# Transformer layers with adaptive norms, rotary attention and gated feed-forward blocks

A Trainium2 kernel in raw Bass, and a series of changes to it. Each change is traced through the code, then its result is given.

The kernel runs four gated feed-forward blocks, two attention mixers with output projections, a key/value projection and a final norm, all on `x` held in SBUF. SP streams weights through two `w_raw` slots, ACT, DVE and GpSimd split fp32 operands into a high and a low part, and PE multiplies them in passes that accumulate in `ps`. In a mixer, the projections of group `g` are interleaved with the sixteen attention steps of group `a = g - 1`: scores, negated maximum, exponential, transpose, weighting by V, scaling. Each pair of heads is then transposed into `ot_ps` and copied into a block of `att`. All order between engines comes from counted semaphores, whose targets in a mixer are mostly computed from the group, step and layer.

## The inputs

The reference program's inputs, by name, type and shape:

~~~text
x: float32 [1, 512, 1024]
c: float32 [1, 1024]
ada_w: float32 [2, 1024, 9216]
ada_b: float32 [2, 9216]
norm_g: float32 [2, 3, 1024]
ffn_w_gate: float32 [2, 2, 1024, 2816]
ffn_w_up: float32 [2, 2, 1024, 2816]
ffn_w_down: float32 [2, 2, 2816, 1024]
moba_w_qkv: float32 [1, 1024, 3072]
moba_w_o: float32 [1, 1024, 1024]
kv_ada_w: float32 [1024, 2048]
kv_ada_b: float32 [2048]
kv_norm_g: float32 [1024]
kv_w: float32 [1024, 6144]
dil_w_q: float32 [1, 1024, 3072]
dil_w_o: float32 [1, 1024, 1024]
final_g: float32 [1024]
~~~

## The kernel

This version passes the check below. Parts that the changes do not touch are left out, as marked.

~~~python
from contextlib import ExitStack
import numpy as np
import concourse.bass as bass
from concourse import mybir
F32 = mybir.dt.float32
F32R = mybir.dt.float32r
BF16 = mybir.dt.bfloat16
ALU = mybir.AluOpType
ACT = mybir.ActivationFunctionType
P = 128
D = 1024
S = 512
F = 2816
HEADS = 16
HD = 64
EPS = 1e-6
KT = D // P
FT = F // P
TT = S // P
G = HEADS // 4
HALF = HD // 2
NB = 3
UNIT = 1024
PAIR = 256
DOWN_KS = (4, 4, 4, 4, 4, 2)
FULL_KS = (4, 4)
ADA_W = 1024
MASKED = -1e30
FAR = 3e38
FFN_UNITS = 2 * FT + 4 * len(DOWN_KS)
PHASES = (("ffn0", FFN_UNITS), ("mixA", 24), ("woA", 8), ("ffn1", FFN_UNITS), ("kv", 48),
# ... lines 32 to 38 left out
UNITS = _u
ADA_IN_FFN = {0: (2, 7), 1: (9, 5), 2: (14, 6), 3: (20, 0)}
SUB_BLOCK = (0, 3, 6, 11, 14, 17)
KV_BLOCK = 9
ADA_BLOCKS = 20
GAIN_KV, GAIN_FINAL = 6, 7
ROUND = {"ffn0": 0, "mixA": 1, "ffn1": 2, "kv": 3, "mixB": 4, "ffn3": 5, "final": 6}
PRE, STEPS = 8, 16
IN_STEPS = 12
def build(nc, x_t, c_col, ada, ada_bias, gains, gate_up, down, mixa_w, kv_w, mixb_w, cos_t, sin_t,
          mask_a, mask_b, ident_in, out):
    with ExitStack() as ctx:
        def sem(name):
            return ctx.enter_context(nc.semaphore(name))
        def sb(stack, name, shape, dt=F32):
            return stack.enter_context(nc.sbuf_tensor(name, shape, dt))
# ... lines 55 to 81 left out
        with ExitStack() as mixer_space:
            cos = sb(mixer_space, "cos", [P, S])
            sin = sb(mixer_space, "sin", [P, S])
            rotated = sb(mixer_space, "rotated", [P, 2, S])
            v_out = sb(mixer_space, "v_out", [P, 4, TT, HD])
            q_raw = sb(mixer_space, "q_raw", [P, NB, S])
            k_raw = sb(mixer_space, "k_raw", [P, NB, S])
            v_raw = sb(mixer_space, "v_raw", [P, NB, TT, HD])
            q_st = sb(mixer_space, "q_st", [P, 2, NB, S], F32R)
            k_hi = sb(mixer_space, "k_hi", [P, 2, NB, S], F32R)
            k_lo = sb(mixer_space, "k_lo", [P, 2, NB, S], F32R)
            v_hi = sb(mixer_space, "v_hi", [P, 2, NB, TT, HD], F32R)
            v_lo = sb(mixer_space, "v_lo", [P, 2, NB, TT, HD], F32R)
            probs = sb(mixer_space, "probs", [P, 2, 6 * P])
            pt_hi = sb(mixer_space, "pt_hi", [P, 6 * P], F32R)
            pt_lo = sb(mixer_space, "pt_lo", [P, 6 * P], F32R)
            o_rows = sb(mixer_space, "o_rows", [P, TT, 4 * HD])
            att = sb(mixer_space, "att", [P, KT, S])
            m_a = sb(mixer_space, "m_a", [P, TT * P], BF16)
            m_b = sb(mixer_space, "m_b", [P, TT, 6 * P], BF16)
            negmax = sb(mixer_space, "negmax", [P, 2])
            denom = sb(mixer_space, "denom", [P, 4])
            rdenom = sb(mixer_space, "rdenom", [P, 2])
        ps = ctx.enter_context(nc.psum_tensor("ps", [P, 8, 512], F32))
        flat = ps[:].rearrange("p b n -> p (b n)")
        rb = ps[:, 4, :]
        stat = ps[:, 5, 0:TT]
        ada_ps = ps[:, 5, 8:8 + KT]
        scores = flat[:, 4 * 512:4 * 512 + 6 * P]
        pt_ps = flat[:, 6 * 512:6 * 512 + 6 * P]
        o_ps = ps[:, 5, 256:256 + HD]
        ot_ps = ps[:, 6, :]
        def scratch(name, shape):
            return nc.dram_tensor(name, shape, F32, kind="Internal").ap()
        dram_q = {"A": scratch("qa", (G, 1, 2, P, S)), "B": scratch("qb", (G, NB, 2, P, S))}
        dram_k = {"A": scratch("ka", (G, 1, 2, P, S)), "B": scratch("kb", (G, NB, 2, P, S))}
        dram_v = {"A": scratch("va", (G, 1, 4, P, TT * HD)), "B": scratch("vb", (G, NB, 4, P, TT * HD))}
        w_landed = [sem("w_landed0"), sem("w_landed1")]
        w_hi_done = sem("w_hi_done")
        w_lo_done = sem("w_lo_done")
        unit_used = sem("unit_used")
        pair_free = sem("pair_free")
        consts_in, x_in, tables_in = sem("consts_in"), sem("x_in"), sem("tables_in")
        c_ready, setup = sem("c_ready"), sem("setup")
        ada_landed = [sem("ada_landed0"), sem("ada_landed1")]
        ada_added = sem("ada_added")
        ada_summed = sem("ada_summed")
        mod_ready = sem("mod_ready")
        col_ready = sem("col_ready")
        silu_done, act_hi_done, act_lo_done = sem("silu_done"), sem("act_hi_done"), sem("act_lo_done")
        x_first = sem("x_first")
        sq_done, sum_done = sem("sq_done"), sem("sum_done")
        stat_done, rms_done, rinv_done = sem("stat_done"), sem("rms_done"), sem("rinv_done")
        diag_done, rb_done = sem("diag_done"), sem("rb_done")
        xar_done, h_hi_done, h_lo_done = sem("xar_done"), sem("h_hi_done"), sem("h_lo_done")
        rope_done = sem("rope_done")
        v_out_done = sem("v_out_done")
        q_stored, k_stored, v_stored = sem("q_stored"), sem("k_stored"), sem("v_stored")
        q_landed, k_landed, v_landed = sem("q_landed"), sem("k_landed"), sem("v_landed")
        prep_hi, prep_lo = sem("prep_hi"), sem("prep_lo")
        s_done, negmax_done, exp_done = sem("s_done"), sem("negmax_done"), sem("exp_done")
        t_done, pt_hi_done, pt_lo_done = sem("t_done"), sem("pt_hi_done"), sem("pt_lo_done")
        pv_done, rd_done, o_done = sem("pv_done"), sem("rd_done"), sem("o_done")
        ot_done = sem("ot_done")
        att_done = sem("att_done")
        y_done, out_stored = sem("y_done"), sem("out_stored")
        carrier = sem("carrier")
        def classes(ap):
            return ap.rearrange("p (c l) -> p c l", c=4)
        def by_class(ap):
            return ap.rearrange("p (l c) -> p c l", c=4)
        def h_count(name):
            order = ("ffn0", "mixA", "woA", "ffn1", "kv", "ffn2", "mixB", "woB", "ffn3")
            return KT * order.index(name)
        def rope_before(name):
            return {"mixA": 0, "kv": 16, "mixB": 40}[name]
        def w_dma(sp, u, slot, src, first=False):
            if not first:
                sp.wait_ge(w_lo_done, u - 1)
            n = src.shape[1]
            sp.dma_start(w_raw[:, slot, 0:n], src).then_inc(w_landed[slot], 16)
        def w_split_hi(act, u, slot, n=UNIT, first=False):
            act.wait_ge(w_landed[slot], u * 8 - slot * 8 + 16)
            if not first:
                act.wait_ge(unit_used, u - 1)
            nc.scalar.copy(w_hi[:, slot, 0:n], w_raw[:, slot, 0:n]).then_inc(w_hi_done, 1)
        def w_split_lo(dve, u, slot, n=UNIT):
            dve.wait_ge(w_hi_done, u + 1)
            nc.vector.tensor_tensor(w_lo[:, slot, 0:n], w_raw[:, slot, 0:n],
                                    w_hi[:, slot, 0:n].bitcast(F32), ALU.subtract).then_inc(w_lo_done, 1)
        def three_passes(out_ap, l_hi, l_lo, r_hi, r_lo, start, stop, skip=False):
            nc.tensor.matmul(out_ap, l_hi, r_hi, start=start, stop=False, skip_group_check=skip)
            nc.tensor.matmul(out_ap, l_hi, r_lo, start=False, stop=False, skip_group_check=skip)
            return nc.tensor.matmul(out_ap, l_lo, r_hi, start=False, stop=stop, skip_group_check=skip)
        def pe_k_tile(bank, slot, k4, in_hi, in_lo, k, last_k):
            for j in range(2):
                cols = slice(k4 * PAIR + j * P, k4 * PAIR + (j + 1) * P)
                mm = three_passes(ps[:, bank + j, :], w_hi[:, slot, cols], w_lo[:, slot, cols],
                                  in_hi[:, k, :], in_lo[:, k, :], k == 0, k == last_k)
            return mm
        def pe_k_tile_v(bank, slot, k4, k, last_k):
            cols = slice(k4 * PAIR, (k4 + 1) * PAIR)
            for t in range(TT):
                o = ps[:, bank + t // 2, (t % 2) * PAIR:(t % 2 + 1) * PAIR]
                tokens = slice(t * P, (t + 1) * P)
                mm = three_passes(o, h_hi[:, k, tokens], h_lo[:, k, tokens],
                                  w_hi[:, slot, cols], w_lo[:, slot, cols],
                                  k == 0 and t % 2 == 0, k == last_k, skip=True)
            return mm
        def pe_stats(pe, r):
# ... lines 192 to 222 left out
            def h_ready(pe, k):
                pe.wait_ge(h_lo_done, h0 + k + 1)
            def body(i, with_ada):
                for b in range(2):
                    pe_pair(pe, i * 4 + u0 + 2 * b, i * 2 + p0 + b, 2 * b, FULL_KS, h_hi, h_lo,
                            h_ready if b == 0 else None)
                if with_ada:
                    pe_ada_sum(pe, i + block0)
# ... lines 231 to 235 left out
            def act_ready(pe, k):
                if k in (0, FT - 2, FT - 1):
                    pe.wait_ge(act_lo_done, FT * f + max(k + 1, FT - 2))
            pe_residual(pe, u0 + 2 * FT, p0 + FT, DOWN_KS, act_hi, act_lo, act_ready)
        def pe_residual(pe, u0, p0, ks, in_hi, in_lo, ready):
            with pe.Fori(0, 2) as i:
                for b in range(2):
                    pe_pair(pe, i * (2 * len(ks)) + u0 + len(ks) * b, i * 2 + p0 + b, 2 * b, ks,
                            in_hi, in_lo, ready if b == 0 else None)
        def pe_wo(pe, name):
            h0 = h_count(name)
            def h_ready(pe, k):
                pe.wait_ge(h_lo_done, h0 + k + 1)
            pe_residual(pe, UNIT0[name], PAIR0[name], FULL_KS, h_hi, h_lo, h_ready)
        def pe_kv(pe):
            u0, p0, h0 = UNIT0["kv"], PAIR0["kv"], h_count("kv")
            def h_ready(pe, k):
                pe.wait_ge(h_lo_done, h0 + k + 1)
# ... lines 254 to 262 left out
        def pe_mixer(pe, name):
            layer = name[-1]
            is_a = layer == "A"
            nb = 1 if is_a else NB
            u0, p0, h0 = UNIT0[name], PAIR0[name], h_count(name)
            st0, hd0 = (0, 0) if is_a else (STEPS * G, HEADS)
            def tiles(s):
                return s % 4 + 1 if is_a else 6
            def substep(g, n):
                pair, k = n // KT, n % KT
                unit, bank = n // 4, 2 * (pair % 2)
                if n % 4 == 0:
                    pe.wait_ge(w_lo_done, g * 6 + u0 + unit + 1)
                if k == 0:
                    pe.wait_ge(pair_free, g * 3 + p0 + pair + (2 if pair == 0 else 1))
                if n < KT:
                    pe.wait_ge(h_lo_done, h0 + k + 1)
                if is_a and pair == 2:
                    mm = pe_k_tile_v(bank, unit % 2, k % 4, k, KT - 1)
                else:
                    mm = pe_k_tile(bank, unit % 2, k % 4, h_hi, h_lo, k, KT - 1)
                if n % 4 == 3:
                    mm.then_inc(unit_used, 1)
            def score(a, s):
                sl, i = (s // 4) % 2, s % 4
                if i == 0:
                    pe.wait_ge(prep_lo, a * 12 + 3 * (hd0 + s // 4) + 2)
                if s >= 1:
                    pe.wait_ge(negmax_done, a * STEPS + st0 + s)
                if not is_a and s >= 3:
                    pe.wait_ge(o_done, a * STEPS + st0 + s - 2)
                tile, past = slice(i * P, (i + 1) * P), slice(0, (i + 1) * P)
                if is_a:
                    qs = [q_st[:, sl, 0, tile]]
                    keys = [(k_hi[:, sl, 0, past], k_lo[:, sl, 0, past], scores[:, past])]
                else:
                    keys = [(k_hi[:, sl, 0, :], k_lo[:, sl, 0, :], scores[:, 0:4 * P])]
                    for b in (1, 2):
                        keys.append((k_hi[:, sl, b, tile], k_lo[:, sl, b, tile],
                                     scores[:, (3 + b) * P:(4 + b) * P]))
                    qs = [q_st[:, sl, b, tile] for b in range(NB)]
                for q, (kh, kl, o) in zip(qs, keys):
                    nc.tensor.matmul(o, q, kh, start=True, stop=False)
                    mm = nc.tensor.matmul(o, q, kl, start=False, stop=True)
                mm.then_inc(s_done, 1)
            def transpose_p(a, s):
                st = a * STEPS + st0 + s
                pe.wait_ge(exp_done, st + 1)
                if s >= 1:
                    pe.wait_ge(pt_lo_done, st)
                if s in (0, 10):
                    pe.wait_ge(att_done, a * 2 + 2 * (st0 // STEPS) + (1 if s == 0 else 2))
                for n in range(tiles(s)):
                    mm = nc.tensor.transpose(pt_ps[:, n * P:(n + 1) * P], probs[:, s % 2, n * P:(n + 1) * P],
                                             ident[:])
                mm.then_inc(t_done, 1)
            def weigh_v(a, s):
                sl = (s // 4) % 2
                pe.wait_ge(pt_lo_done, a * STEPS + st0 + s + 1)
                if s % 4 == 0:
                    pe.wait_ge(prep_lo, a * 12 + 3 * (hd0 + s // 4) + 3)
                if s >= 1:
                    pe.wait_ge(o_done, a * STEPS + st0 + s)
                if not is_a:
                    pe.wait_ge(negmax_done, a * STEPS + st0 + min(s + 3, STEPS))
                n_last = tiles(s) - 1
                for n in range(tiles(s)):
                    b, t = (0, n) if n < 4 else (n - 3, s % 4)
                    cols = slice(n * P, (n + 1) * P)
                    mm = three_passes(o_ps, pt_hi[:, cols], pt_lo[:, cols], v_hi[:, sl, b, t, :],
                                      v_lo[:, sl, b, t, :], n == 0, n == n_last)
                mm.then_inc(pv_done, 1)
            def transpose_o(a, hp):
                pe.wait_ge(o_done, a * STEPS + st0 + 8 * hp + 8)
                pe.wait_ge(pt_lo_done, a * STEPS + st0 + (10 if hp == 0 else 16))
                for t in range(TT):
                    mm = nc.tensor.transpose(ot_ps[:, t * P:(t + 1) * P], o_rows[:, t, hp * P:(hp + 1) * P], ident[:])
                mm.then_inc(ot_done, 1)
            def group(g, gemm, attend):
                a = None if g is None else g - 1
                if g is None:
                    a = G - 1
                if gemm:
                    for n in range(PRE):
                        substep(g, n)
                if not attend:
                    for n in range(PRE, 24):
                        substep(g, n)
                    return
                for s in range(STEPS):
                    score(a, s)
                    if gemm and s < IN_STEPS:
                        substep(g, PRE + s)
                    if s >= 2:
# ... lines 357 to 376 left out
        def ada_dma(sp, block, k, first=False):
            v = block * KT + k
            if not first:
                sp.wait_ge(ada_added, v - 1)
            sp.dma_start(ada_raw[:, k % 2, :], ada[block, k]).then_inc(ada_landed[k % 2], 16)
# ... lines 382 to 393 left out
        def mod_store(dve, block):
            dve.wait_ge(ada_summed, block + 1)
            nc.vector.tensor_tensor(mod[:, bass.ds(block, 1), :], ps[:, 5:6, 8:8 + KT],
                                    mod_bias[:, bass.ds(block, 1), :], ALU.add).then_inc(mod_ready, 1)
        NORMS = ("ffn0", "mixA", "ffn1", "kv", "ffn2", "mixB", "ffn3")
        def sum_clear(dve, r):
            dve.wait_ge(stat_done, r)
            nc.vector.memset(tmp[:, 2, :], 0.0).then_inc(sum_done, 1)
        def act_rms(act, r):
            act.wait_ge(stat_done, r + 1)
            nc.scalar.activation(rms[:], stat, ACT.Sqrt, bias=eps[:, 0:1], scale=1.0 / D).then_inc(rms_done, 1)
# ... lines 405 to 437 left out
        def act_norm(act, name, block):
            x0, view = KT * NORMS.index(name), by_class if name == "mixA" else classes
            for k in range(KT):
                act.wait_ge(xar_done, x0 + k + 1)
                nc.scalar.activation(view(h_hi[:, k, :]), classes(tmp[:, 3 + k % 2, :]), ACT.Identity,
                                     bias=mod[:, block, k:k + 1]).then_inc(h_hi_done, 1)
        def split_sizes(ks, j):
            return ks[(j + 2) % len(ks)] * PAIR
        def act_residual(act, name, u0, p0, ks, r, res):
            n_u = len(ks)
            def body(i, last):
                for b in range(2):
                    u, p = i * (2 * n_u) + u0 + n_u * b, i * 2 + p0 + b
                    stop = last and b == 1
                    for j in range(n_u - 2 if stop else n_u - 1):
                        w_split_hi(act, u + j + 2, j % 2, split_sizes(ks, j))
                    for j in range(2):
                        n = i * 4 + 2 * b + j
                        if j == 0:
                            act.wait_ge(x_first, i * 2 + 4 * res + b + 1)
                        else:
                            act.wait_ge(pair_free, p + 3)
                        act.wait_ge(sum_done, n + 9 * r)
                        nc.scalar.activation(tmp[:, j:j + 1, :], x[:, bass.ds(n, 1), :],
                                             ACT.Square).then_inc(sq_done, 1)
                    if not stop:
                        w_split_hi(act, u + n_u + 1, (n_u - 1) % 2, split_sizes(ks, n_u - 1))
            loop_of_two(act, body, name == "ffn3")
# ... lines 466 to 500 left out
        def act_ffn(act, f, r_next):
            name = f"ffn{f}"
            u0, p0 = UNIT0[name], PAIR0[name]
            with act.Fori(0, FT // 2) as i:
                for b in range(2):
# ... lines 506 to 509 left out
                    act.wait_ge(pair_free, p + 1)
                    nc.scalar.activation(silu_g[:, b, :], ps[:, 2 * b, :], ACT.Silu).then_inc(silu_done, 1)
                    act.wait_ge(pair_free, p + 3)
                    nc.scalar.copy(act_hi[:, bass.ds(i * 2 + b, 1), :],
                                   prod[:, b:b + 1, :]).then_inc(act_hi_done, 1)
            act_residual(act, name, u0 + 2 * FT, p0 + FT, DOWN_KS, r_next, (0, 2, 3, 5)[f])
        def dve_ffn(dve, f, r_next, block, col_n):
# ... lines 517 to 523 left out
            def body(i, with_ada):
                for b in range(2):
# ... lines 526 to 534 left out
                    dve.wait_ge(silu_done, t + FT * f + 1)
                    nc.vector.tensor_tensor(prod[:, b, :], ps[:, 2 * b + 1, :], silu_g[:, b, :],
                                            ALU.mult).then_inc(pair_free, 1)
                    dve.wait_ge(act_hi_done, t + FT * f + 1)
# ... lines 539 to 549 left out
        def sp_ffn(sp, f):
            u0 = UNIT0[f"ffn{f}"]
            block0, blocks = ADA_IN_FFN[f]
            def body(i, with_ada, last=False):
                for b in range(2):
                    for kh in range(2):
                        src = down[f, 0] if last and b == 1 else gate_up[f, i * 2 + b + 1]
                        w_dma(sp, i * 4 + u0 + 2 * b + kh + 2, kh, src[:, kh * UNIT:(kh + 1) * UNIT])
                        if with_ada:
# ... lines 559 to 570 left out
            def down_units(pair, first):
                for j, kn in enumerate(DOWN_KS):
                    if j >= first:
                        w_dma(sp, pair * n_u + d0 + j, j % 2, down[f, pair, :, j * UNIT:j * UNIT + kn * PAIR])
            down_units(0, 2)
            with sp.Fori(1, 4) as pair:
                down_units(pair, 0)
        def rope_multiply(dve, bank, rope_n):
            dve.wait_ge(rope_done, rope_n)
            for n, (src, table) in enumerate(((0, cos), (1, sin), (1, cos), (0, sin))):
                op = nc.vector.tensor_tensor(tmp[:, n, :], ps[:, bank + src, :], table[:], ALU.mult)
            op.then_inc(pair_free, 1)
        def rope_store(pool, pair, rope_n, busy, busy_n, dst, dst_sem):
            pool.wait_ge(pair_free, pair + 3)
            pool.wait_ge(busy, busy_n)
            nc.gpsimd.tensor_tensor(rotated[:, 0, :], tmp[:, 0, :], tmp[:, 1, :],
                                    ALU.subtract).then_inc(rope_done, 1)
            nc.gpsimd.tensor_tensor(rotated[:, 1, :], tmp[:, 2, :], tmp[:, 3, :],
                                    ALU.add).then_inc(rope_done, 1)
            pool.wait_ge(rope_done, rope_n + 2)
            pool.sem_inc(carrier, 1)
            pool.dma_start(dst.rearrange("h p t -> p h t"), rotated[:]).then_inc(dst_sem, 16)
        def v_copy(dve, bank, n):
            dve.wait_ge(v_stored, n * 16)
            for half in range(2):
                op = nc.vector.tensor_copy(
                    v_out[:, :, 2 * half:2 * half + 2, :].rearrange("p j t d -> p t j d"),
                    ps[:, bank + half, :].rearrange("p (t j d) -> p t j d", t=2, j=4))
                if half == 0:
                    op.then_inc(v_out_done, 1)
            op.then_inc(pair_free, 1)
        def v_store(pool, pair, dst):
            pool.wait_ge(pair_free, pair + 3)
            pool.sem_inc(carrier, 1)
            pool.dma_start(dst.rearrange("j p n -> p j n"),
                           v_out[:].rearrange("p j t d -> p j (t d)")).then_inc(v_stored, 16)
        def act_kv(act):
            u0 = UNIT0["kv"]
            with act.Fori(0, G * NB) as i:
                for j in range(4):
                    w_split_hi(act, i * 4 + u0 + 2 + j, j % 2)
        def dve_kv(dve):
            u0, p0 = UNIT0["kv"], PAIR0["kv"]
            dve.wait_ge(tables_in, 16 * 3 + 32)
            with dve.Fori(0, G * NB) as i:
                w_split_lo(dve, i * 4 + u0 + 2, 0)
                w_split_lo(dve, i * 4 + u0 + 3, 1)
                dve.wait_ge(unit_used, i * 4 + u0 + 2)
                rope_multiply(dve, 0, i * 2 + rope_before("kv"))
                w_split_lo(dve, i * 4 + u0 + 4, 0)
                w_split_lo(dve, i * 4 + u0 + 5, 1)
                dve.wait_ge(unit_used, i * 4 + u0 + 4)
                v_copy(dve, 2, i + 4)
        def pool_kv(pool):
            p0 = PAIR0["kv"]
            with pool.Fori(0, G * NB) as i:
                rope_store(pool, i * 2 + p0, i * 2 + rope_before("kv"), k_stored, i * 16 + 64,
                           dram_k["B"].rearrange("g b h p t -> (g b) h p t")[i], k_stored)
                v_store(pool, i * 2 + p0 + 1, dram_v["B"].rearrange("g b j p n -> (g b) j p n")[i])
        def sp_kv(sp):
            u0 = UNIT0["kv"]
# ... lines 632 to 649 left out
        TABLES = {"mixA": 48, "kv": 80, "mixB": 128}
        def head_load(sp, layer, a, j):
            is_a = layer == "A"
            nb = 1 if is_a else NB
            hd0 = 0 if is_a else HEADS
            sp.wait_ge(prep_lo, a * 12 + 3 * (hd0 + j))
            sp.wait_ge(k_stored, a * 16 + 16 if is_a else 16 * 16)
            for copy in range(2):
                for half in range(2):
                    row = 64 * copy + 32 * half
                    sp.dma_start(k_raw[row:row + 32, 0:nb, :],
                                 dram_k[layer][a, :, half, 32 * j:32 * j + 32, :]
                                 .rearrange("b i t -> i b t")).then_inc(k_landed, 16)
            sp.wait_ge(v_stored, a * 16 + 16 if is_a else 16 * 16)
            sp.dma_start(v_raw[:, 0:nb].rearrange("p b t d -> p b (t d)"),
                         dram_v[layer][a, :, j].rearrange("b p n -> p b n")).then_inc(v_landed, 16)
            sp.wait_ge(q_stored, a * 16 + 16 if is_a else a * 48 + 64 + 48)
            for copy in range(2):
                for half in range(2):
# ... lines 669 to 672 left out
        def mixer_bases(name):
            is_a = name[-1] == "A"
            return is_a, 1 if is_a else NB, 0 if is_a else HEADS, 0 if is_a else STEPS * G
# ... lines 676 to 683 left out
                def unit(j):
                    if gemm:
                        w_dma(sp, g * 6 + u0 + j, j % 2, weights[g * 6 + j])
# ... lines 687 to 701 left out
        def act_mixer(act, name):
            is_a, nb, hd0, st0 = mixer_bases(name)
            u0 = UNIT0[name]
            def prep(a, j):
# ... lines 706 to 713 left out
            def exp(a, s):
                w = (s % 4 + 1 if is_a else 6) * P
                act.wait_ge(negmax_done, a * STEPS + st0 + s + 1)
                nc.scalar.activation(probs[:, s % 2, 0:w], probs[:, s % 2, 0:w], ACT.Exp,
                                     bias=negmax[:, s % 2:s % 2 + 1], scale=-1.0,
                                     accum_out=denom[:, s % 4:s % 4 + 1]).then_inc(exp_done, 1)
            def round_pt(a, s):
                w = (s % 4 + 1 if is_a else 6) * P
                act.wait_ge(t_done, a * STEPS + st0 + s + 1)
                nc.scalar.copy(pt_hi[:, 0:w], pt_ps[:, 0:w]).then_inc(pt_hi_done, 1)
            def att_copy(a, hp):
                act.wait_ge(ot_done, a * 2 + 2 * (st0 // STEPS) + hp + 1)
                nc.scalar.copy(att[:, bass.ds(a * 2 + hp, 1), :], ps[:, 6:7, :]).then_inc(att_done, 1)
            def group(g, a, gemm, attend):
                def split(j):
                    if gemm:
                        w_split_hi(act, g * 6 + u0 + j, j % 2)
# ... lines 731 to 733 left out
                split(3)
                if not attend:
                    for j in (4, 5, 6, 7):
                        split(j)
                    return
                for s in range(STEPS):
                    exp(a, s)
                    if s in (4, 8, 12):
                        split(3 + s // 4)
                    if s in (2, 6, 10):
                        prep(a, (s + 2) // 4)
                    if s == 11:
                        att_copy(a, 0)
                    if s >= 1:
                        round_pt(a, s - 1)
                round_pt(a, 15)
                split(7)
                att_copy(a, 1)
            group(0, None, True, False)
            with act.Fori(1, G) as g:
                group(g, g - 1, True, True)
            group(None, G - 1, False, True)
        def act_wo(act, name, r_next):
            view = by_class if name == "woA" else classes
            for k in range(KT):
                if k in (0, KT - 1):
                    act.wait_ge(att_done, (KT if name == "woA" else 2 * KT) + (1 if k else 0))
                nc.scalar.copy(classes(h_hi[:, k, :]), view(att[:, k, :])).then_inc(h_hi_done, 1)
            act_residual(act, name, UNIT0[name], PAIR0[name], FULL_KS, r_next, 1 if name == "woA" else 4)
        def dve_wo(dve, name, r_next, block, col_n):
            h0, view = h_count(name), by_class if name == "woA" else classes
            for k in range(KT):
                dve.wait_ge(h_hi_done, h0 + k + 1)
                nc.vector.tensor_tensor(classes(h_lo[:, k, :]), view(att[:, k, :]),
                                        classes(h_hi[:, k, :].bitcast(F32)),
                                        ALU.subtract).then_inc(h_lo_done, 1)
            dve_residual(dve, name, UNIT0[name], PAIR0[name], FULL_KS, r_next,
                         1 if name == "woA" else 4, block, 1.0, col_n)
        def dve_mixer(dve, name):
            is_a, nb, hd0, st0 = mixer_bases(name)
            u0, p0, rope0 = UNIT0[name], PAIR0[name], rope_before(name)
            dve.wait_ge(tables_in, TABLES[name])
            def negated_max(a, s):
                i = s % 4
                w = (i + 1 if is_a else 6) * P
                mask = m_a[:, (3 - i) * P:TT * P] if is_a else m_b[:, i, :]
                dve.wait_ge(s_done, a * STEPS + st0 + s + 1)
                dve.sem_inc(carrier, 1)
                nc.vector.tensor_tensor_reduce(
                    out=probs[:, s % 2, 0:w], in0=scores[:, 0:w], in1=mask, scale=-(HD ** -0.5),
                    scalar=FAR, op0=ALU.add, op1=ALU.min,
                    accum_out=negmax[:, s % 2:s % 2 + 1]).then_inc(negmax_done, 1)
            def o_scale(a, s):
                st = a * STEPS + st0 + s
                dve.wait_ge(exp_done, st + 1)
                nc.vector.reciprocal(rdenom[:, s % 2:s % 2 + 1],
                                     denom[:, s % 4:s % 4 + 1]).then_inc(rd_done, 1)
                dve.wait_ge(rd_done, st + 1)
                dve.wait_ge(pv_done, st + 1)
                j = s // 4
                nc.vector.tensor_scalar(o_rows[:, s % 4, j * HD:(j + 1) * HD], o_ps,
                                        rdenom[:, s % 2:s % 2 + 1], None, ALU.mult).then_inc(o_done, 1)
            def split_pt(a, s):
                w = (s % 4 + 1 if is_a else 6) * P
                dve.wait_ge(pt_hi_done, a * STEPS + st0 + s + 1)
                nc.vector.tensor_tensor(pt_lo[:, 0:w], pt_ps[:, 0:w], pt_hi[:, 0:w].bitcast(F32),
                                        ALU.subtract).then_inc(pt_lo_done, 1)
            def read_out(g, pair):
                dve.wait_ge(unit_used, g * 6 + u0 + 2 * pair + 2)
                if is_a and pair == 2:
                    v_copy(dve, 0, g)
                else:
                    per = 4 if is_a else 6
                    rope_multiply(dve, 2 * (pair % 2), g * per + rope0 + 2 * pair)
            def group(g, a, gemm, attend):
                def split(j):
                    if gemm:
                        w_split_lo(dve, g * 6 + u0 + j, j % 2)
                split(2)
                split(3)
                if not attend:
                    read_out(g, 0)
                    split(4)
# ... lines 817 to 843 left out
            group(None, G - 1, False, True)
        def pool_mixer(pool, name):
            layer = name[-1]
            is_a, nb, hd0, st0 = mixer_bases(name)
            p0, rope0 = PAIR0[name], rope_before(name)
            def prep(a, j):
                n, sl = a * 12 + 3 * (hd0 + j), j % 2
                pool.wait_ge(prep_hi, n + 1)
                nc.gpsimd.tensor_tensor(k_lo[:, sl, 0:nb, :], k_raw[:, 0:nb, :],
                                        k_hi[:, sl, 0:nb, :].bitcast(F32), ALU.subtract).then_inc(prep_lo, 1)
                pool.wait_ge(prep_hi, n + 2)
                pool.wait_ge(prep_lo, n + 1)
                q_low = q_st[64:P, sl, 0:nb, :]
                nc.gpsimd.tensor_tensor(q_low, q_raw[64:P, 0:nb, :], q_low.bitcast(F32),
                                        ALU.subtract).then_inc(prep_lo, 1)
                pool.wait_ge(prep_hi, n + 3)
                pool.wait_ge(prep_lo, n + 2)
                nc.gpsimd.tensor_tensor(v_lo[:, sl, 0:nb].rearrange("p b t d -> p (b t d)"),
                                        v_raw[:, 0:nb].rearrange("p b t d -> p (b t d)"),
                                        v_hi[:, sl, 0:nb].rearrange("p b t d -> p (b t d)").bitcast(F32),
                                        ALU.subtract).then_inc(prep_lo, 1)
            def store(g, pair):
                p = g * 3 + p0 + pair
                if not is_a:
                    rope_store(pool, p, g * 6 + rope0 + 2 * pair, q_stored, g * 48 + 64 + 16 * pair,
                               dram_q["B"][g, pair], q_stored)
                elif pair == 0:
                    rope_store(pool, p, g * 4 + rope0, k_stored, g * 16, dram_q["A"][g, 0], q_stored)
                elif pair == 1:
                    rope_store(pool, p, g * 4 + rope0 + 2, q_stored, g * 16 + 16, dram_k["A"][g, 0],
                               k_stored)
                else:
                    v_store(pool, p, dram_v["A"][g, 0])
            def group(g, a, gemm, attend):
                if attend:
# ... lines 879 to 890 left out
            group(0, None, True, False)
            with pool.Fori(1, G) as g:
                group(g, g - 1, True, True)
            group(None, G - 1, False, True)
        block = ctx.enter_context(nc.Block())
        @block.sync
        def _(sp):
            sp.dma_start(c_in[:], c_col).then_inc(consts_in, 16)
            sp.dma_start(mod_bias[:], ada_bias).then_inc(consts_in, 16)
            sp.dma_start(gain[:], gains).then_inc(consts_in, 16)
            sp.dma_start(ident[:], ident_in).then_inc(consts_in, 16)
            for n in range(2):
                w_dma(sp, n, n, gate_up[0, 0, :, n * UNIT:(n + 1) * UNIT], first=True)
            sp.dma_start(x[:], x_t).then_inc(x_in, 16)
            for b in range(2):
                for k in range(KT):
                    ada_dma(sp, b, k, first=b == 0 and k < 2)
            sp_ffn(sp, 0)
            sp_mixer(sp, "mixA", mixa_w)
            sp_ffn(sp, 1)
            sp_kv(sp)
            sp_ffn(sp, 2)
            sp_mixer(sp, "mixB", mixb_w)
            sp_ffn(sp, 3)
            for k in range(KT):
                sp.wait_ge(y_done, k + 1)
                sp.dma_start(out[k], x[:, k, :]).then_inc(out_stored, 16)
            sp.wait_ge(out_stored, 16 * KT)
        @block.scalar
        def _(act):
            act.sem_inc(att_done, 1)
            act.wait_ge(consts_in, 16 * 4)
            nc.scalar.activation(c_act[:], c_in[:], ACT.Silu).then_inc(c_ready, 1)
            w_split_hi(act, 0, 0, first=True)
            w_split_hi(act, 1, 1, first=True)
            act.wait_ge(x_in, 16)
            for n in range(KT):
                if n >= 2:
                    act.wait_ge(sum_done, n)
                nc.scalar.activation(tmp[:, n % 2, :], x[:, n, :], ACT.Square).then_inc(sq_done, 1)
            act.wait_ge(setup, 2)
            act_rms(act, 0)
            act_norm(act, "ffn0", SUB_BLOCK[0])
            act_ffn(act, 0, 1)
            act_rms(act, 1)
            act_norm(act, "mixA", SUB_BLOCK[1])
            act_mixer(act, "mixA")
            act_wo(act, "woA", 2)
            act_rms(act, 2)
            act_norm(act, "ffn1", SUB_BLOCK[2])
            act_ffn(act, 1, 3)
            act_rms(act, 3)
            act_norm(act, "kv", KV_BLOCK)
            act_kv(act)
            act_norm(act, "ffn2", SUB_BLOCK[3])
            act_ffn(act, 2, 4)
            act_rms(act, 4)
            act_norm(act, "mixB", SUB_BLOCK[4])
            act_mixer(act, "mixB")
            act_wo(act, "woB", 5)
            act_rms(act, 5)
            act_norm(act, "ffn3", SUB_BLOCK[5])
            act_ffn(act, 3, 6)
            act_rms(act, 6)
        @block.vector
        def _(dve):
            nc.vector.memset(ones[:], 1.0).then_inc(setup, 1)
            nc.vector.memset(eps[:], EPS).then_inc(setup, 1)
            nc.vector.memset(a_col[:], 0.0).then_inc(pair_free, 1)
            nc.vector.memset(g_col[:], 0.0).then_inc(pair_free, 1)
            w_split_lo(dve, 0, 0)
            w_split_lo(dve, 1, 1)
            nc.vector.memset(tmp[:, 2, :], 0.0).then_inc(sum_done, 1)
            for n in range(KT):
                dve.wait_ge(sq_done, n + 1)
                dve.wait_ge(sum_done, n + 1)
                nc.vector.tensor_tensor(tmp[:, 2, :], tmp[:, 2, :], tmp[:, n % 2, :],
                                        ALU.add).then_inc(sum_done, 1)
            dve.wait_ge(c_ready, 1)
            for b in range(2):
                for k in range(KT):
                    ada_add(dve, b, k)
                if b == 0:
                    dve_diag(dve, 0)
                mod_store(dve, b)
            col = 1
            dve.wait_ge(pair_free, 2)
            dve_norm(dve, "ffn0", 0, SUB_BLOCK[0], 0, col)
            dve_ffn(dve, 0, 1, SUB_BLOCK[0] + 2, col + 1)
            dve_diag(dve, 1)
            dve_norm(dve, "mixA", 1, SUB_BLOCK[1], 1, col + 2)
            dve_mixer(dve, "mixA")
            dve_wo(dve, "woA", 2, SUB_BLOCK[1] + 2, col + 3)
            dve_diag(dve, 2)
            dve_norm(dve, "ffn1", 2, SUB_BLOCK[2], 2, col + 4)
            dve_ffn(dve, 1, 3, SUB_BLOCK[2] + 2, col + 5)
            dve_diag(dve, 3)
            dve_norm(dve, "kv", 3, KV_BLOCK, GAIN_KV, col + 6)
            dve_kv(dve)
            dve_norm(dve, "ffn2", 3, SUB_BLOCK[3], 3, col + 7)
            dve_ffn(dve, 2, 4, SUB_BLOCK[3] + 2, col + 8)
            dve_diag(dve, 4)
            dve_norm(dve, "mixB", 4, SUB_BLOCK[4], 4, col + 9)
            dve_mixer(dve, "mixB")
            dve_wo(dve, "woB", 5, SUB_BLOCK[4] + 2, col + 10)
            dve_diag(dve, 5)
            dve_norm(dve, "ffn3", 5, SUB_BLOCK[5], 5, col + 11)
            dve_ffn(dve, 3, 6, SUB_BLOCK[5] + 2, col + 12)
            dve_diag(dve, 6)
            dve.wait_ge(rb_done, 7)
            for k in range(KT):
                nc.vector.scalar_tensor_tensor(out=x[:, k, :], in0=x[:, k, :],
                                               scalar=gain[:, GAIN_FINAL, k:k + 1], in1=rb,
                                               op0=ALU.mult, op1=ALU.mult).then_inc(y_done, 1)
        @block.gpsimd
        def _(pool):
            pool_mixer(pool, "mixA")
            pool_kv(pool)
            pool_mixer(pool, "mixB")
        @block.tensor
        def _(pe):
            pe.wait_ge(setup, 2)
            pe.wait_ge(consts_in, 16 * 4)
            pe_ada_sum(pe, 0)
            pe_stats(pe, ROUND["ffn0"])
            pe_ada_sum(pe, 1)
            pe_ffn(pe, 0)
            pe_stats(pe, ROUND["mixA"])
            pe_mixer(pe, "mixA")
            pe_wo(pe, "woA")
            pe_stats(pe, ROUND["ffn1"])
            pe_ffn(pe, 1)
            pe_stats(pe, ROUND["kv"])
            pe_kv(pe)
            pe_ffn(pe, 2)
            pe_stats(pe, ROUND["mixB"])
            pe_mixer(pe, "mixB")
            pe_wo(pe, "woB")
            pe_stats(pe, ROUND["ffn3"])
            pe_ffn(pe, 3)
            pe_stats(pe, ROUND["final"])
def class_order():
    return np.arange(S).reshape(S // 4, 4).T.reshape(-1)
def rope_tables():
    inv = (1.0 / (np.float32(10000.0) ** (np.arange(0, HD, 2, dtype=np.float32) / np.float32(HD)))).astype(np.float32)
    token = np.stack([np.arange(S), class_order()]).astype(np.float32)
    ang = np.tile(token[:, None, :] * inv[None, :, None], (1, 4, 1))
    return np.cos(ang), np.sin(ang)
# ... lines 1039 to 1050 left out
def pack_pair(w):
    k, n = w.shape
    return w.reshape(k // P, P, n).transpose(1, 0, 2).reshape(P, k // P * n)
def pack_units(pairs):
    packed = np.stack([pack_pair(w) for w in pairs])
    return packed.reshape(len(pairs), P, 2, UNIT).transpose(0, 2, 1, 3).reshape(2 * len(pairs), P, UNIT)
def rotary_columns(w):
    return w.reshape(D, 4, 2, HALF).transpose(0, 2, 1, 3).reshape(D, PAIR)
def columns(v):
    v = v.reshape(v.shape[:-1] + (KT, P))
    return np.moveaxis(v, -1, 0)
def kernel(**inputs):
# ... lines 1063 to 1072 left out
    def halves(w):
        return w.reshape((4,) + w.shape[2:])
# ... lines 1075 to 1078 left out
    def out_pairs(w):
        return [w[:, n * PAIR:(n + 1) * PAIR] for n in range(4)]
    def group_columns(w, g):
        return w[:, g * PAIR:(g + 1) * PAIR]
# ... lines 1083 to 1113 left out
    aps = [nc.dram_tensor(name, a.shape, mybir.dt.from_np(a.dtype), kind="ExternalInput").ap()
           for name, a in arrays.items()]
    out = nc.dram_tensor("out", (KT, P, S), F32, kind="ExternalOutput").ap()
# ... lines 1117 to 1122 left out
~~~

## The check

Each version is built for the chip and then run in the instruction-level simulator with its race detector on. The run must end, and the outputs must be finite and agree with the reference within bounds. A version can fail by a data race (a PSUM bank conflict among them), a semaphore race, a deadlock, NaN or inf, wrong values, a read of memory that it has not written, or a refusal by the build. The simulator fills memory that was never written with NaN and refuses most reads of bytes that still belong to an earlier tile.

## Change 1, to the kernel above

~~~diff
--- before.py
+++ after.py
@@ -109,7 +109,7 @@
         ada_ps = ps[:, 5, 8:8 + KT]
         scores = flat[:, 4 * 512:4 * 512 + 6 * P]
         pt_ps = flat[:, 6 * 512:6 * 512 + 6 * P]
-        o_ps = ps[:, 5, 256:256 + HD]
+        o_ps = ps[:, 7, 256:256 + HD]
         ot_ps = ps[:, 6, :]
         def scratch(name, shape):
             return nc.dram_tensor(name, shape, F32, kind="Internal").ap()
@@ -757,7 +757,7 @@
             view = by_class if name == "woA" else classes
             for k in range(KT):
                 if k in (0, KT - 1):
-                    act.wait_ge(att_done, (KT if name == "woA" else 2 * KT) + (1 if k else 0))
+                    act.wait_ge(att_done, (KT if name == "woA" else 2 * KT) - (0 if k else 1))
                 nc.scalar.copy(classes(h_hi[:, k, :]), view(att[:, k, :])).then_inc(h_hi_done, 1)
             act_residual(act, name, UNIT0[name], PAIR0[name], FULL_KS, r_next, 1 if name == "woA" else 4)
         def dve_wo(dve, name, r_next, block, col_n):
~~~

This change moves `o_ps` from bank 5 to bank 7 of `ps` and lowers the two `att_done` counts that `act_wo` waits for. Two things are to be checked: whether accesses to `o_ps` stay ordered against those to the part of `pt_ps` in bank 7, and whether each `att_done` count in `act_wo` covers the `att_copy` writes of the blocks read after it.

`pt_ps` spans 768 columns from bank 6, so its tail is columns 0 to 255 of bank 7, beside the new `o_ps` at 256 to 319. In layer A `tiles(s)` is at most 4, so `pt_ps` stays within the 512 columns of bank 6. The two share a bank only in layer B, after `act_wo` for "woA".

`act.sem_inc(att_done, 1)` remains, so the eight `att_copy` calls of layer A bring the count to 9. At `k == 7` the wait is now for 8, which stands for seven copies. Block 6 is already covered: at `a = 3`, `s == 10`, `transpose_p` waits for 8, and its `t_done` holds `round_pt`. Block 7 is written by the eighth copy, the last call of the mixer on ACT, and `act_wo` reads `att[:, 7, :]` without a wait that includes it.

The Trainium skill's VectorE page says that engine order does not make a same-engine read-after-write safe. It measures stale reads in the op directly behind the writer. Here seven copies intervene, so what is broken is the required ordering.

Verdict: it fails with a data race.

Result: the version failed with a data race.

~~~text
RaceCondition: Single-core race (core 0)
READ(att) without proper synchronization with prior op WRITE(att) which is Activation instruction #357, but this READ is only synchronized with Activation instructions through #356.
Prior Instruction I-2233 : ACT TensorCopy wait:S[ot_done]>=8 out=[dt.float32@att_set+3584:[[4096, 128], [1, 512]]] in=[dt.float32@ps_set+3072:[[4096, 128], [1, 512]]]  update:S[att_done]++1
Current Instruction I-2243 : ACT TensorCopy wait:S[att_done]>=8 out=[dt.float32r@h_hi_set+3584:[[4096, 128], [1, 512]]] in=[dt.float32@att_set+3584:[[4096, 128], [1, 4], [4, 128]]]  update:S[h_hi_done]++1
~~~

## Change 2, to the kernel above

~~~diff
--- before.py
+++ after.py
@@ -287,8 +287,7 @@
                 sl, i = (s // 4) % 2, s % 4
                 if i == 0:
                     pe.wait_ge(prep_lo, a * 12 + 3 * (hd0 + s // 4) + 2)
-                if s >= 1:
-                    pe.wait_ge(negmax_done, a * STEPS + st0 + s)
+                pe.wait_ge(negmax_done, a * STEPS + st0 + s)
                 if not is_a and s >= 3:
                     pe.wait_ge(o_done, a * STEPS + st0 + s - 2)
                 tile, past = slice(i * P, (i + 1) * P), slice(0, (i + 1) * P)
@@ -308,10 +307,8 @@
             def transpose_p(a, s):
                 st = a * STEPS + st0 + s
                 pe.wait_ge(exp_done, st + 1)
-                if s >= 1:
-                    pe.wait_ge(pt_lo_done, st)
-                if s in (0, 10):
-                    pe.wait_ge(att_done, a * 2 + 2 * (st0 // STEPS) + (1 if s == 0 else 2))
+                pe.wait_ge(pt_lo_done, st)
+                pe.wait_ge(att_done, a * 2 + 2 * (st0 // STEPS) + (1 if s >= 10 else 0))
                 for n in range(tiles(s)):
                     mm = nc.tensor.transpose(pt_ps[:, n * P:(n + 1) * P], probs[:, s % 2, n * P:(n + 1) * P],
                                              ident[:])
@@ -757,7 +754,7 @@
             view = by_class if name == "woA" else classes
             for k in range(KT):
                 if k in (0, KT - 1):
-                    act.wait_ge(att_done, (KT if name == "woA" else 2 * KT) + (1 if k else 0))
+                    act.wait_ge(att_done, (KT if name == "woA" else 2 * KT) - (0 if k else 1))
                 nc.scalar.copy(classes(h_hi[:, k, :]), view(att[:, k, :])).then_inc(h_hi_done, 1)
             act_residual(act, name, UNIT0[name], PAIR0[name], FULL_KS, r_next, 1 if name == "woA" else 4)
         def dve_wo(dve, name, r_next, block, col_n):
@@ -918,7 +915,6 @@
             sp.wait_ge(out_stored, 16 * KT)
         @block.scalar
         def _(act):
-            act.sem_inc(att_done, 1)
             act.wait_ge(consts_in, 16 * 4)
             nc.scalar.activation(c_act[:], c_in[:], ACT.Silu).then_inc(c_ready, 1)
             w_split_hi(act, 0, 0, first=True)
~~~

This change drops the initial `act.sem_inc(att_done, 1)`, restates the `att_done` counts in `transpose_p` and `act_wo`, and issues several waits at every step. Two things are to be checked: whether each `att_done` count matches the `att_copy` calls that must have finished, and whether the `negmax_done` and `pt_lo_done` waits at `s == 0` can be met by work already issued.

ACT calls `att_copy` twice per group, `hp` 0 in step 11 ahead of `round_pt(a, 10)` and `hp` 1 at the end, so `att_done` now equals the copies finished. For `s` below 10 `transpose_p` waits for 2a of them (2a + 8 in layer B), every copy of earlier groups. From `s == 10` it waits for one more, this group's `hp` 0. Each wait therefore protects `ot_ps` in bank 6 before `pt_ps` overwrites it. `act_wo` waits for 7 and then 8 in "woA", 15 and then 16 in "woB", which covers blocks 0 to 6 and then block 7.

At `s == 0` `transpose_p` asks `pt_lo_done` for 16a + st0. Its `att_done` wait already needs `att_copy(a-1, 1)`, hence `transpose_o(a-1, 1)`, which waited for that same number. `score(a, 0)` asks `negmax_done` for 16a + st0. One call of PE's `group` serves one `a`; the previous call's `transpose_p` at step 15 waited on `exp_done`, and that `exp` waited on the same `negmax_done` count. For the first group the counts are 0 in layer A and 64 in layer B, all of layer A.

Verdict: it passes the check.

Result: the version passed the check.

## Change 3, on top of change 2

~~~diff
--- before.py
+++ after.py
@@ -288,8 +288,6 @@
                 if i == 0:
                     pe.wait_ge(prep_lo, a * 12 + 3 * (hd0 + s // 4) + 2)
                 pe.wait_ge(negmax_done, a * STEPS + st0 + s)
-                if not is_a and s >= 3:
-                    pe.wait_ge(o_done, a * STEPS + st0 + s - 2)
                 tile, past = slice(i * P, (i + 1) * P), slice(0, (i + 1) * P)
                 if is_a:
                     qs = [q_st[:, sl, 0, tile]]
@@ -915,6 +913,7 @@
             sp.wait_ge(out_stored, 16 * KT)
         @block.scalar
         def _(act):
+            act.sem_inc(att_done, 1)
             act.wait_ge(consts_in, 16 * 4)
             nc.scalar.activation(c_act[:], c_in[:], ACT.Silu).then_inc(c_ready, 1)
             w_split_hi(act, 0, 0, first=True)
~~~

This change removes the `o_done` wait from `score` and adds `act.sem_inc(att_done, 1)` at the start of the scalar block. Two things are to be checked: whether `score` writes bank 5 only after `o_scale` has finished reading `o_ps` there, and whether the `att_done` counts in `transpose_p` and `act_wo` still stand for the required number of finished `att_copy` calls.

`scores` covers 768 columns from bank 4 and reaches bank 5, where `o_ps` lies, only with six tiles, in layer B. Layer A writes `scores[:, past]`, at most 512 columns of bank 4. The removed wait stood under `not is_a`, so layer A is untouched by its loss and reaches the second place first.

ACT's first instruction sets `att_done` to 1. In layer A with `a = 0`, `s == 10`, `transpose_p` waits for 0 + 0 + 1 = 1, already met with no copy done. `transpose_o(0, 0)` precedes it on PE: in the version it starts from, only `att_copy(0, 0)`, which waits on `ot_done`, could supply that 1. The other waits are `exp_done` of step 10 and `pt_lo_done` of step 9, and ACT issues `exp(10)` and `round_pt(9)` before it reaches `att_copy` in step 11.

So PE may write three tiles into columns 0 to 383 of bank 6 while ACT copies `ot_ps` from that bank, or before it does. The Trainium skill's PSUM page names such a PE write against a ScalarE read as a collision. `act_wo` is one copy short too, but runs later.

Verdict: it fails with a data race.

Result: the version failed with a data race.

~~~text
PsumBankConflict: PSUM bank conflict (core 0): Activation READ(ps) and the earlier PE WRITE(ps) both use PSUM bank 6, partitions 0-31, and nothing orders them: the earlier instruction is PE instruction #2125 and engine Activation is only synchronized with PE instructions through #2122. Two engines may not access one 2048-byte PSUM bank within the same 32-partition quadrant at the same time, reads included and whether or not their bytes overlap (here partitions 0-127 on PE and 0-127 on Activation): the bank is one single-ported RAM per partition and the hardware does not arbitrate. On trn2 the NEFF runs to completion and NRT reports TRAINIUM_NC_ERROR_TYPE_PSUM_COLLISION (NRT_EXEC_COMPLETED_WITH_ERR, code 1004), a colliding read can return corrupted data and a colliding Activation or DVE write is mostly dropped; measured for every pairing of a PE write, an Activation read or write and a DVE read or write in one block, clean across quadrants and across banks. Order the two with a semaphore wait, or put them on different banks. (neuron-cc's scheduler fences such pairs, in a pass concourse does not run; Tile serializes the accesses to each PSUM bank.)
[cut]
~~~

## Change 4, on top of change 2

This one passes the check and is taken as given; a later change starts from it.

~~~diff
--- before.py
+++ after.py
@@ -142,8 +142,7 @@
         s_done, negmax_done, exp_done = sem("s_done"), sem("negmax_done"), sem("exp_done")
         t_done, pt_hi_done, pt_lo_done = sem("t_done"), sem("pt_hi_done"), sem("pt_lo_done")
         pv_done, rd_done, o_done = sem("pv_done"), sem("rd_done"), sem("o_done")
-        ot_done = sem("ot_done")
-        att_done = sem("att_done")
+        ot_done, att_done = sem("ot_done"), sem("att_done")
         y_done, out_stored = sem("y_done"), sem("out_stored")
         carrier = sem("carrier")
         def classes(ap):
@@ -318,8 +317,7 @@
                 pe.wait_ge(pt_lo_done, a * STEPS + st0 + s + 1)
                 if s % 4 == 0:
                     pe.wait_ge(prep_lo, a * 12 + 3 * (hd0 + s // 4) + 3)
-                if s >= 1:
-                    pe.wait_ge(o_done, a * STEPS + st0 + s)
+                pe.wait_ge(o_done, a * STEPS + st0 + s)
                 if not is_a:
                     pe.wait_ge(negmax_done, a * STEPS + st0 + min(s + 3, STEPS))
                 n_last = tiles(s) - 1
@@ -584,8 +582,8 @@
                                     ALU.subtract).then_inc(rope_done, 1)
             nc.gpsimd.tensor_tensor(rotated[:, 1, :], tmp[:, 2, :], tmp[:, 3, :],
                                     ALU.add).then_inc(rope_done, 1)
+            pool.wait_ge(setup, 2)
             pool.wait_ge(rope_done, rope_n + 2)
-            pool.sem_inc(carrier, 1)
             pool.dma_start(dst.rearrange("h p t -> p h t"), rotated[:]).then_inc(dst_sem, 16)
         def v_copy(dve, bank, n):
             dve.wait_ge(v_stored, n * 16)
@@ -597,8 +595,8 @@
                     op.then_inc(v_out_done, 1)
             op.then_inc(pair_free, 1)
         def v_store(pool, pair, dst):
+            pool.wait_ge(setup, 2)
             pool.wait_ge(pair_free, pair + 3)
-            pool.sem_inc(carrier, 1)
             pool.dma_start(dst.rearrange("j p n -> p j n"),
                            v_out[:].rearrange("p j t d -> p j (t d)")).then_inc(v_stored, 16)
         def act_kv(act):
~~~

## Change 5, on top of change 2

~~~diff
--- before.py
+++ after.py
@@ -109,7 +109,7 @@
         ada_ps = ps[:, 5, 8:8 + KT]
         scores = flat[:, 4 * 512:4 * 512 + 6 * P]
         pt_ps = flat[:, 6 * 512:6 * 512 + 6 * P]
-        o_ps = ps[:, 5, 256:256 + HD]
+        o_ps = ps[:, 7, 256:256 + HD]
         ot_ps = ps[:, 6, :]
         def scratch(name, shape):
             return nc.dram_tensor(name, shape, F32, kind="Internal").ap()
@@ -142,8 +142,7 @@
         s_done, negmax_done, exp_done = sem("s_done"), sem("negmax_done"), sem("exp_done")
         t_done, pt_hi_done, pt_lo_done = sem("t_done"), sem("pt_hi_done"), sem("pt_lo_done")
         pv_done, rd_done, o_done = sem("pv_done"), sem("rd_done"), sem("o_done")
-        ot_done = sem("ot_done")
-        att_done = sem("att_done")
+        ot_done, att_done = sem("ot_done"), sem("att_done")
         y_done, out_stored = sem("y_done"), sem("out_stored")
         carrier = sem("carrier")
         def classes(ap):
@@ -288,8 +287,6 @@
                 if i == 0:
                     pe.wait_ge(prep_lo, a * 12 + 3 * (hd0 + s // 4) + 2)
                 pe.wait_ge(negmax_done, a * STEPS + st0 + s)
-                if not is_a and s >= 3:
-                    pe.wait_ge(o_done, a * STEPS + st0 + s - 2)
                 tile, past = slice(i * P, (i + 1) * P), slice(0, (i + 1) * P)
                 if is_a:
                     qs = [q_st[:, sl, 0, tile]]
@@ -318,10 +315,6 @@
                 pe.wait_ge(pt_lo_done, a * STEPS + st0 + s + 1)
                 if s % 4 == 0:
                     pe.wait_ge(prep_lo, a * 12 + 3 * (hd0 + s // 4) + 3)
-                if s >= 1:
-                    pe.wait_ge(o_done, a * STEPS + st0 + s)
-                if not is_a:
-                    pe.wait_ge(negmax_done, a * STEPS + st0 + min(s + 3, STEPS))
                 n_last = tiles(s) - 1
                 for n in range(tiles(s)):
                     b, t = (0, n) if n < 4 else (n - 3, s % 4)
@@ -753,8 +746,6 @@
         def act_wo(act, name, r_next):
             view = by_class if name == "woA" else classes
             for k in range(KT):
-                if k in (0, KT - 1):
-                    act.wait_ge(att_done, (KT if name == "woA" else 2 * KT) - (0 if k else 1))
                 nc.scalar.copy(classes(h_hi[:, k, :]), view(att[:, k, :])).then_inc(h_hi_done, 1)
             act_residual(act, name, UNIT0[name], PAIR0[name], FULL_KS, r_next, 1 if name == "woA" else 4)
         def dve_wo(dve, name, r_next, block, col_n):
~~~

This change moves `o_ps` to bank 7, joins two semaphore declarations, and removes waits from `score`, `weigh_v` and `act_wo`. Two things are to be checked: whether `weigh_v` and `transpose_p` write bank 7 only after `o_scale` has read the previous `o_ps`, and whether `act_wo` reads each block of `att` only after its `att_copy` has completed.

In layer A `tiles(s)` is at most 4, so `pt_ps` fills only bank 6 and `o_ps` has bank 7 to itself; the two meet there only with the six tiles of layer B, after "woA". `weigh_v` keeps its `pt_lo_done` wait, raised by DVE, which also runs `o_scale`. The second place decides whichever way this one turns out.

`att_copy` writes block 2a + `hp`. `transpose_p` waits for copy `(a, 0)` from `s == 10` and for copy `(a, 1)` at the next group's `s == 0`, and its `t_done` holds `round_pt` on ACT. That orders ACT behind the seven copies of blocks 0 to 6. The eighth, `att_copy(3, 1)`, comes after `round_pt(a, 15)` and is the mixer's last call on ACT.

`act_wo` then issues eight `nc.scalar.copy` calls without any wait, and the one at `k == 7` reads `att[:, 7, :]`. The Trainium skill's VectorE page says same-engine order does not make a read-after-write safe. Its stale reads are in the op directly behind, and here seven copies intervene, so the broken thing is the required ordering: the read of block 7 is unordered.

Verdict: it fails with a data race.

Result: the version failed with a data race.

~~~text
RaceCondition: Single-core race (core 0)
READ(att) without proper synchronization with prior op WRITE(att) which is Activation instruction #357, but this READ is only synchronized with Activation instructions through #356.
Prior Instruction I-2232 : ACT TensorCopy wait:S[ot_done]>=8 out=[dt.float32@att_set+3584:[[4096, 128], [1, 512]]] in=[dt.float32@ps_set+3072:[[4096, 128], [1, 512]]]  update:S[att_done]++1
Current Instruction I-2240 : ACT TensorCopy out=[dt.float32r@h_hi_set+3584:[[4096, 128], [1, 512]]] in=[dt.float32@att_set+3584:[[4096, 128], [1, 4], [4, 128]]]  update:S[h_hi_done]++1
  Fil
~~~

## Change 6, on top of change 4

~~~diff
--- before.py
+++ after.py
@@ -286,7 +286,8 @@
                 sl, i = (s // 4) % 2, s % 4
                 if i == 0:
                     pe.wait_ge(prep_lo, a * 12 + 3 * (hd0 + s // 4) + 2)
-                pe.wait_ge(negmax_done, a * STEPS + st0 + s)
+                if s >= 1:
+                    pe.wait_ge(negmax_done, a * STEPS + st0 + s)
                 if not is_a and s >= 3:
                     pe.wait_ge(o_done, a * STEPS + st0 + s - 2)
                 tile, past = slice(i * P, (i + 1) * P), slice(0, (i + 1) * P)
@@ -582,8 +583,8 @@
                                     ALU.subtract).then_inc(rope_done, 1)
             nc.gpsimd.tensor_tensor(rotated[:, 1, :], tmp[:, 2, :], tmp[:, 3, :],
                                     ALU.add).then_inc(rope_done, 1)
-            pool.wait_ge(setup, 2)
             pool.wait_ge(rope_done, rope_n + 2)
+            pool.sem_inc(carrier, 1)
             pool.dma_start(dst.rearrange("h p t -> p h t"), rotated[:]).then_inc(dst_sem, 16)
         def v_copy(dve, bank, n):
             dve.wait_ge(v_stored, n * 16)
@@ -595,8 +596,8 @@
                     op.then_inc(v_out_done, 1)
             op.then_inc(pair_free, 1)
         def v_store(pool, pair, dst):
-            pool.wait_ge(setup, 2)
             pool.wait_ge(pair_free, pair + 3)
+            pool.sem_inc(carrier, 1)
             pool.dma_start(dst.rearrange("j p n -> p j n"),
                            v_out[:].rearrange("p j t d -> p j (t d)")).then_inc(v_stored, 16)
         def act_kv(act):
~~~

This change limits the `negmax_done` wait in `score` to `s >= 1` and replaces the `setup` waits in `rope_store` and `v_store` with `pool.sem_inc(carrier, 1)`. Two things are to be checked: whether `score` at `s == 0` writes `scores` only after the previous group's last `negated_max`, and whether each Pool `dma_start` begins only after `rotated` or `v_out` is complete.

PE writes `scores` in `score` and DVE reads it in `negated_max`, sixteen times per group. One call of PE's `group` serves one `a`, so `score(a, 0)` stands behind `transpose_p(a-1, 15)`. That transpose waited for `exp_done` at 16(a-1) + st0 + 16. The `exp` of that step first waited for `negmax_done` at the same number, 16a + st0, which is exactly the count dropped at `s == 0`. The sixteenth read is therefore complete before the new write. Layer A's first group needs 0; layer B's needs 64, reached in `pe_mixer(pe, "mixA")`, which the tensor block calls earlier. Steps 1 to 15 keep their own wait.

In `rope_store` each of two GpSimd writes of `rotated` adds 1 to `rope_done`, and the DMA stands behind `pool.wait_ge(rope_done, rope_n + 2)`. In `v_store` it stands behind `pool.wait_ge(pair_free, pair + 3)`: two start-up increments plus `pair + 1` pairs, the last raised by the second half of `v_copy`. The Trainium skill's DMA page puts such waits on the issuing sequencer, so the `carrier` increment in between weakens neither. `setup` counted the memsets of `ones` and `eps`, which these DMAs do not read.

Verdict: it passes the check.

Result: the version passed the check.
